# A change to a kernel

A Trainium2 kernel in raw Bass. Each change is traced through the code before it is run; then its result is given, and at the end why.

## The inputs

From the reference program:

~~~python
D_MODEL = 2048
BATCH = 1
SEQ = 256
DEPTH = 1
DEC_BATCH = 8
DEC_SEQ = 1
PAST_LEN = 2048
PAGE_SIZE = 128
A_HEADS = 4
A_DK = 128
A_DV = 128
A_WIDTH = A_HEADS * A_DV
B_HEADS = 8
B_DK = 128
B_DV = 128
B_WIDTH = B_HEADS * B_DV
C_BLOCKS = 8
C_WIDTH = 512
C_BLOCK = C_WIDTH // C_BLOCKS
RG_C = 8.0
CONV_W = 4
MIX_WIDTH = A_WIDTH + B_WIDTH + C_WIDTH
D_FF = -(-8 * D_MODEL // (3 * 256)) * 256
CHUNK = 64
NORM_EPS = 1e-6
L2_EPS = 1e-6
IN_SIZES = (A_HEADS * A_DK, A_HEADS * A_DK, A_WIDTH, A_WIDTH,
            B_HEADS * B_DK, B_HEADS * B_DK, B_WIDTH, B_WIDTH,
            B_HEADS, B_HEADS,
            C_WIDTH, C_WIDTH)
IN_TOTAL = sum(IN_SIZES)
kernel_name = "hybrid_hgrn2_gdn_rglru_decode_step"
~~~

The reference program's inputs, by name, type and shape:

~~~text
x_prompt: float32 [1, 256, 2048]
x_sample: float32 [8, 1, 2048]
state_hgrn: float32 [1, 8, 4, 128, 128]
state_gdn: float32 [1, 8, 8, 128, 128]
state_gdn_conv: float32 [1, 8, 3, 3072]
state_rglru_h: float32 [1, 8, 512]
state_rglru_conv: float32 [1, 8, 3, 512]
ln_mix_pre: float32 [1, 2048]
ln_mix_post: float32 [1, 2048]
ln_ffn_pre: float32 [1, 2048]
ln_ffn_post: float32 [1, 2048]
w_in: float32 [1, 2048, 7184]
w_out: float32 [1, 2048, 2048]
a_lb_logits: float32 [1, 512]
a_norm: float32 [1, 128]
b_conv_w: float32 [1, 4, 3072]
b_A_log: float32 [1, 8]
b_dt_bias: float32 [1, 8]
b_norm: float32 [1, 128]
c_conv_w: float32 [1, 4, 512]
c_conv_b: float32 [1, 512]
c_wa: float32 [1, 8, 64, 64]
c_ba: float32 [1, 512]
c_wx: float32 [1, 8, 64, 64]
c_bx: float32 [1, 512]
c_lam: float32 [1, 512]
w_gate: float32 [1, 2048, 5632]
w_up: float32 [1, 2048, 5632]
w_down: float32 [1, 5632, 2048]
~~~

## The kernel

This version passes the check below. Parts that the changes do not touch are left out, as marked.

~~~python
from contextlib import ExitStack
from math import log
import concourse.bass as bass
from concourse import mybir
F32 = mybir.dt.float32
F32R = mybir.dt.float32r
ALU = mybir.AluOpType
ACT = mybir.ActivationFunctionType
AX = mybir.AxisListType
ds = bass.ds
P = 128
L = 256
NB = 8
T = L + NB
D = 2048
KT = D // P
FF = 5632
FT = FF // P
EPS = 1e-6
CK = 4
CC = 256
RING = 4
AHEAD = RING - 1
# ... lines 24 to 32 left out
OUT_GROUPS, FF_PAIRS, DOWN_GROUPS = 8, 22, 8
# ... lines 34 to 36 left out
DOWN_CH = FT // CK
# ... lines 38 to 40 left out
G_MIX_PRE, G_MIX_POST, G_FFN_PRE, G_FFN_POST, RG_H, C_CONV = 0, 16, 32, 48, 64, 96
B_CONV, C_BIAS, C_BA, C_BX, C_LAM, A_NORM, B_NORM, C_HIST = 112, 208, 212, 216, 220, 224, 225, 226
PCOLS = 322
F_B, F_BETA, F_BETAEXP, F_KEND, F_EEND, F_G = range(6)
SERIES = [1 / 15, 1 / 13, 1 / 11, 1 / 9, 1 / 7, 1 / 5, 1 / 3, 1.0]
def hybrid_layer(nc, x_prompt, x_sample, state_hgrn, state_gdn, state_gdn_conv, state_rglru_h, state_rglru_conv,
# ... lines 47 to 51 left out
    with ExitStack() as ctx:
        at = [16640]
        place = {}
        def put(name, shape, dt=F32, offset=None):
            size = 4
            for s in shape[1:]:
                size *= s
            if offset is None:
                offset = at[0]
                at[0] += -(-size // 32) * 32
            assert offset + size <= 229368, (name, offset + size)
            place[name] = offset
            return nc.alloc_sbuf_tensor_at(name, [*shape], dt, offset=offset)
        def sem(name):
            return ctx.enter_context(nc.semaphore(name))
        xT = put("xT", [P, KT, T])
        act_hi = put("act_hi", [P, KT, T], F32R)
        act_lo = put("act_lo", [P, KT, T], F32R)
# ... lines 70 to 74 left out
        ones = put("ones", [P, P])
        params = put("params", [P, PCOLS])
        consts = put("consts", [P, 4])
        rbc = put("rbc", [P, T])
        ident = masks[:, 0, :]
        eps = consts[:, 0:1]
        overlay = at[0]
        cat_hi = put("cat_hi", [P, KT, T], F32R)
        cat_lo = put("cat_lo", [P, KT, T], F32R)
        qkv = put("qkv", [P, 4, 2, T])
# ... lines 85 to 89 left out
        hist_b = put("hist_b", [P, NB, 3, 24])
# ... lines 91 to 95 left out
        small = put("small", [P, 6, 16])
        S = put("S", [P, 2, 2, P])
        sq = put("sq", [P, 4, T])
        rs = put("rs", [P, 4, T])
        nrm = put("nrm", [P, 2, 2, T])
        oT = put("oT", [P, 2, T])
        nwT = put("nwT", [P, 2, P])
        decay = put("decay", [P, 4, P])
        eb = put("eb", [P, 4, P])
        kb = put("kb", [P, 4, P])
# ... lines 106 to 108 left out
        AT = put("AT", [P, 4, P])
# ... lines 110 to 125 left out
        v_tm = rsv[:, 0:512].rearrange("p (x t) -> p x t", x=4)
        ke_tm = rsv[:, 512:1024].rearrange("p (x t) -> p x t", x=4)
        ca = put("ca", [P, 4, T], offset=place["decay"])
# ... lines 129 to 139 stand in the diff
        bcA = put("bcA", [P, 8], offset=place["decay"] + 3648)
        bcD = put("bcD", [P, 8], offset=place["decay"] + 3680)
        gb = put("gb", [P, 2, 16], offset=place["decay"] + 3712)
        mixg = put("mixg", [P, KT, T], offset=place["decay"])
# ... lines 144 to 146 left out
        after = overlay + 2 * FT * T * 4
# ... lines 148 to 152 left out
        ps = ctx.enter_context(nc.psum_tensor("ps", [P, 8, 512], F32))
# ... lines 154 to 157 left out
        raw_in = [sem(f"raw_in{i}") for i in range(RING)]
        hi_done = sem("hi_done")
        lo_done = sem("lo_done")
        pe_used = sem("pe_used")
        drained = [sem("drained0"), sem("drained1")]
        g_done = sem("g_done")
        raw_q = sem("raw_q")
# ... lines 165 to 173 stand in the diff
            "ks", "qkp", "qk", "us", "sdec", "ub", "sn", "os", "osq", "oss", "oln", "ors", "og", "ohi", "olo",
            "ld", "st")}
        a_ = {n: sem("ha_" + n) for n in (
            "k", "ln", "lf", "b", "d", "ab", "e", "ex", "w", "tr", "tm", "at", "pr", "rd", "fs", "vs", "q")}
        c_ = {n: sem("rg_" + n) for n in ("pre", "r", "prei", "i", "a", "x", "h", "hi", "lo")}
        o_pe = sem("o_pe"); o_sq = sem("o_sq"); o_r = sem("o_r"); o_y = sem("o_y"); o_g = sem("o_g")
        tl_pe = sem("tl_pe"); tl_cp = sem("tl_cp"); tl_out = sem("tl_out"); old_out = sem("old_out")
        o_pool = sem("o_pool")
        gate_act = sem("gate_act"); gate_r = sem("gate_r"); ff_hi = sem("ff_hi")
        y_pe = sem("y_pe"); y_cp = sem("y_cp"); y_out = sem("y_out")
        block = ctx.enter_context(nc.Block())
        @block.sync
        def _(sp):
# ... lines 187 to 191 left out
            def load(c, slot, src, first=False):
                if not first:
                    sp.wait_ge(lo_done, c - RING + 1)
                sp.dma_start(raw[:, slot], src).then_inc(raw_in[slot], 16)
# ... lines 196 to 208 stand in the diff
            sp.dma_start(stage[112:113, 1], a_norm).then_inc(par_in, 16)
            sp.dma_start(stage[113:114, 1], b_norm).then_inc(par_in, 16)
            sp.dma_start(stage[0:96, 2], state_rglru_conv[0].rearrange("b j (k p) -> (b j k) p", p=P)).then_inc(par_in, 16)
            hist = state_gdn_conv[0].rearrange("b j (k p) -> (b j k) p", p=P)
            for n in range(4):
                sp.dma_start(stage[:, 3 + n], hist[P * n:P * n + P, :]).then_inc(par_in, 16)
            sp.dma_start(stage[0:64, 7], hist[512:576, :]).then_inc(par_in, 16)
# ... lines 216 to 224 stand in the diff
            for r in range(A_ROUNDS):
                for q in range(4):
                    in_group(SLOTS * (B_ROUNDS + r) + 4 * q, slice(512 * q + CC * r, 512 * q + CC * r + CC))
# ... lines 228 to 243 left out
            for t in range(3):
                n = P if t < 2 else NB
                dst = y_prompt[0, t * P:(t + 1) * P, :] if t < 2 else y_sample[:, 0, :]
                sp.wait_ge(y_cp, 4 * t + 4)
                sp.dma_start(dst, ytok[0:n, t]).then_inc(y_out, 16)
            sp.wait_ge(y_out, 48)
        @block.gpsimd
        def _(pool):
            steps = [0]
            passed = sem("passed")
            def const(ins):
                ins.then_inc(pool_c, 1)
                steps[0] += 1
                pool.wait_ge(pool_c, steps[0])
# ... lines 258 to 268 left out
            for l in range(1, LEVELS + 1):
# ... lines 270 to 273 left out
                const(pool.affine_select(out=v, in_=v, compare_op=ALU.is_ge, fill=0.0, base=0,
                                         pattern=[[-2 * m, P // (2 * m)], [0, 2 * m]], channel_multiplier=1))
                const(pool.affine_select(out=v, in_=v, compare_op=ALU.is_ge, fill=0.0, base=m - 1,
# ... lines 277 to 283 stand in the diff
                    pool.wait_ge(conv_done, n)
                hv = params[:, C_HIST:C_HIST + 96].rearrange("p (b j k) -> p b j k", j=3, k=4) if is_c else hist_b
                wv = params[:, C_CONV:C_CONV + 16].rearrange("p (j k) -> p j k", k=4) if is_c else \
# ... lines 287 to 373 left out
            def residual_pool(n, src, dst, base):
# ... lines 375 to 380 left out
                pool.tensor_tensor(dst[:, s], xT[:, s], src[:, s], ALU.add).then_inc(o_pool, 1)
# ... lines 382 to 387 left out
        def _(pe):
# ... lines 389 to 402 left out
                    last.then_inc(pe_used, 1)
            def bank_free(par, n):
# ... lines 405 to 447 stand in the diff
                pe.matmul(ps[:, 6, 64:80], upper[:, :], g2, start=True, stop=True)
                pe.matmul(ps[:, 6, 80:96], ones[:, :], g2, start=True, stop=True)
                pe.matmul(ps[:, 6, 128:256], ones[0:8, :], sel[:, :, :, :], start=True, stop=True).then_inc(st_pe, 1)
            def b_step(hp, n):
                if hp == 1:
                    pe.wait_ge(mx["sq"], n + 1)
# ... lines 454 to 471 left out
                if hp == 5:
                    pe.wait_ge(mx["nrm"], 2 * n + 2)
# ... lines 474 to 484 left out
                if hp == 7:
                    pe.wait_ge(mx["kb"], n + 1)
# ... lines 487 to 629 left out
            def round_(r, mixer):
                for pos in range(SLOTS):
                    q = pos // 4
                    if pos % 4 == 0:
                        bank_free(q % 2, 2 * r + q // 2)
# ... lines 635 to 642 stand in the diff
            round_(4, lambda hp: b_step(hp, 3))
            round_(5, lambda hp: a_step(hp, 4, 0))
            round_(6, lambda hp: a_step(hp, 5, 1))
# ... lines 646 to 655 left out
            for s, (g, i) in enumerate(OUT_START):
# ... lines 657 to 660 left out
                if s == 6:
                    pe.wait_ge(c_["lo"], 1)
                chunk(OUT_C0 + s, s % RING, g, 4 * i, KT, cat_hi, cat_lo, begin=4)
                if s == 0:
                    pe.wait_ge(wbd_in, 64)
# ... lines 666 to 671 left out
            for g in range(2, OUT_GROUPS):
                bank_free(g % 2, (OUT_G0 + g) // 2)
                for i in range(4):
# ... lines 675 to 679 left out
                    if g == 2 and i == 3:
# ... lines 681 to 685 left out
                        pe.transpose(ps[0:80, 6, 3 * P:4 * P], tc[:, 0:80], ident).then_inc(tl_pe, 1)
            out_stats(0, 7)
            for n in range(2):
# ... lines 689 to 708 stand in the diff
            out_stats(8, 7)
            for q in range(12):
                t, k0 = q // 4, 4 * (q % 4)
# ... lines 712 to 722 left out
        def _(act):
            def A(out, in_, f=ACT.Copy, **kw):
                return act.activation(out, in_, f, **kw)
            def split(turn, slot, first=False):
                act.wait_ge(raw_in[slot], 16 * turn + 16)
                if not first:
                    act.wait_ge(pe_used, RING * turn + slot - RING + 1)
# ... lines 730 to 776 stand in the diff
                act.wait_ge(pe_used, 4 * g + 4)
            def evac_conv(g, par, n, slot, tail, tile0):
# ... lines 779 to 784 left out
            def silu_conv(n, which, f=ACT.Silu):
                act.wait_ge(conv_done, n + 1)
                A(qkv[:, which, :, 0:L], conv[:, :, 0:L], f).then_inc(silu_done, 1)
                A(qkv[:, which, :, L:T], conv[:, :, L + 3:CW:CONVW], f).then_inc(silu_done, 1)
            def evac_plain(g, par, which, f):
                acc_ready(g)
                A(qkv[:, which], acc(par), f).then_inc(drained[par], 1)
            def b_step(pos, n):
                first = isinstance(n, int) and n == 0
                if pos == 0:
# ... lines 795 to 797 left out
                    A(sq[:, :, :], qkv[:, 0:2].rearrange("p a j t -> p (a j) t"), ACT.Square).then_inc(mx["sq"], 1)
                if pos == 1:
# ... lines 800 to 803 left out
                    A(rs[:, :, :], ps[:, 4:8, 0:T], ACT.Ln, bias=eps).then_inc(mx["ln"], 1)
                    act.wait_ge(mx["ln"], n + 1)
                    A(rs[:, :, :], rs[:, :, :], ACT.Exp, scale=-0.5).then_inc(mx["rs"], 1)
                if pos == 2:
                    act.wait_ge(mx["d"], 2 * n + 1)
                    A(eb[:, :, :], quad(4), ACT.Exp).then_inc(mx["eb"], 1)
                if pos == 3:
                    act.wait_ge(mx["d"], 2 * n + 2)
                    A(decay[:, :, :], decay[:, :, :], ACT.Exp).then_inc(mx["dec"], 1)
# ... lines 813 to 876 left out
            def round_(r, kind, prev, mixer):
                for pos in range(SLOTS):
                    slot, turn = (pos + AHEAD) % RING, (pos + AHEAD) // RING
                    split(4 * r + turn, slot, first=(isinstance(r, int) and r == 0 and pos + AHEAD < RING))
                    q = pos // 4
                    if pos in (4, 8, 12):
                        evac_group(r, kind, q - 1)
                    if prev and pos == 6:
                        act.wait_ge(drained[1], 2 * r)
                        A(qkv[:, 3], qkv[:, 3], ACT.Silu).then_inc(g_done, 1)
                    if kind == "a" and pos == 6:
                        act.wait_ge(drained[0], 2 * r + 1)
                        A(qkv[:, 0], qkv[:, 0], ACT.Silu).then_inc(g_done, 1)
                    if kind == "b" and pos in (6, 10, 14):
                        if not isinstance(r, int) or r > 0:
                            act.wait_ge(mx["nrm"], 2 * r)
                            if pos == 14:
                                act.wait_ge(mx["us"], 6 * r)
                        silu_conv(3 * r + q - 1, q - 1)
                    if kind == "c" and pos in (6, 10):
                        free_qkv(r, q - 1)
                        silu_conv(12 + q - 1, q - 1, ACT.Copy)
                    mixer(pos)
                    if prev and pos == 1:
                        if not isinstance(r, int) or r > 1:
                            act.wait_ge(mx["og"], 2 * r - 2)
                        evac_plain(4 * r - 1, 1, 3, ACT.Copy)
# ... lines 904 to 914 left out
            def free_qkv(r, q):
                n = r - 1
                if n < B_ROUNDS:
                    act.wait_ge(mx["nrm"], 2 * n + 2)
# ... lines 919 to 924 left out
                else:
                    act.wait_ge(a_["tr"], n - B_ROUNDS + 1)
# ... lines 927 to 932 stand in the diff
                round_(r, "b", True, lambda pos: b_step(pos, r - 1))
            round_(4, "a", True, lambda pos: b_step(pos, 3))
            round_(5, "a", True, lambda pos: a_step(pos, 4, 0))
            round_(6, "c", True, lambda pos: a_step(pos, 5, 1))
            def out_evac(g, par, n, k, c_ready, gain, dst):
# ... lines 938 to 942 left out
                A(sqo[:, k % 2], acc(par), ACT.Square).then_inc(o_sq, 1)
# ... lines 944 to 948 left out
            def rg_step(pos):
# ... lines 950 to 952 left out
                if pos == 1:
                    act.wait_ge(c_["r"], 1)
                    for t in range(4):
                        A(nrm[:, t // 2, t % 2], ps[:, 4 + t, 0:T], ACT.Sigmoid,
                          bias=params[:, C_BA + t:C_BA + t + 1]).then_inc(c_["prei"], 1)
                if pos == 2:
                    act.wait_ge(c_["i"], 1)
                    for t in range(4):
                        A(rs[:, t], ps[:, 4 + t, 0:T], ACT.Sigmoid,
                          bias=params[:, C_BX + t:C_BX + t + 1]).then_inc(c_["prei"], 1)
                    act.wait_ge(c_["prei"], 4)
                    act.wait_ge(st_dve, 34)
                    for t in range(4):
                        A(ca[:, t], nrm[:, t // 2, t % 2], ACT.Exp, scale=lamc[:, 0, t:t + 1]).then_inc(c_["a"], 1)
                    for t in range(4):
                        A(cth[:, t], nrm[:, t // 2, t % 2], ACT.Tanh, scale=lamc[:, 1, t:t + 1]).then_inc(c_["a"], 1)
# ... lines 969 to 978 left out
                    g = pos // 4 - 1
                    out_evac(g, g % 2, 0, g, OUT_C0 + 4 * g + 4, G_MIX_POST, mixg)
# ... lines 981 to 990 stand in the diff
            out_norm(0, 4)
            for q in range(4):
# ... lines 993 to 998 left out
                last.then_inc(nz_hi, 1)
# ... lines 1000 to 1002 left out
            def hid_split(g):
                act.wait_ge(drained[1], g + FF_G0 // 2 + 1)
                act.wait_ge(tl_out, 16 * 20)
                A(hid_hi[:, ds(2 * g, 2)], hidF[:, :, :]).then_inc(ff_hi, 1)
            for i in range(8):
                slot, turn = (i + AHEAD) % RING, (i + AHEAD) // RING
                split(FF_C0 // RING + turn, slot)
                if i < 4:
                    A(hF[:, 4 * i:4 * i + 4], xT[:, 4 * i:4 * i + 4], ACT.Square).then_inc(nz_sq, 1)
# ... lines 1012 to 1018 stand in the diff
                for i in range(8):
                    slot, turn = (i + AHEAD) % RING, (i + AHEAD) // RING
                    split(2 * g + FF_C0 // RING + turn, slot)
                    if i == 1:
# ... lines 1023 to 1034 stand in the diff
            out_evac(g - 1, (g - 1) % 2, 8, g - 1, DOWN_C0 + DOWN_CH * g, G_FFN_POST, ffg)
            out_norm(1, 4)
            for q in range(0, 12):
                t, k0 = q // 4, 4 * (q % 4)
                n = P if t < 2 else NB
                act.wait_ge(y_pe, q + 1)
                A(ytok[0:n, t, k0 * P:k0 * P + 512], ps[0:n, q % 4, :]).then_inc(y_cp, 1)
        @block.vector
        def _(dve):
            mul, add, sub = ALU.mult, ALU.add, ALU.subtract
            tt, stt, tsc = dve.tensor_tensor, dve.scalar_tensor_tensor, dve.tensor_scalar
# ... lines 1046 to 1077 stand in the diff
                dve.wait_ge(st_dve, 9)
                dve.wait_ge(bc_in, 32)
# ... lines 1080 to 1086 stand in the diff
                    n[0] += 1
                    dve.wait_ge(st_dve, n[0])
                link(tsc(zz[:, 2, :], zz[:, 1, :], 2.0, None, add))
# ... lines 1090 to 1093 left out
                for c in SERIES[1:-1]:
                    link(stt(zz[:, 4, :], zz[:, 4, :], c, zz[:, 3, :], add, mul))
                link(stt(zz[:, 4, :], zz[:, 4, :], 1.0, zz[:, 2, :], add, mul))
                link(tsc(zz[:, 5, :], zz[:, 0, :], 0.0, None, ALU.max))
# ... lines 1098 to 1104 stand in the diff
                    link(tt(sel[:, i], gt[0:8, 2, c0:c0 + 8].unsqueeze(2).broadcast_to([8, 8, 8]),
                            ident[0:8, 0:8].unsqueeze(1).broadcast_to([8, 8, 8]), mul))
                assert n[0] == 28 + 1, n[0]
                gtv = gt[:, 0:2, :].rearrange("p c (f k j) -> p c f k j", f=2, k=4)
                for c in range(2):
# ... lines 1110 to 1121 stand in the diff
            def link(ins, base=0):
                ins.then_inc(chain, 1)
                chained[0] += 1
                dve.wait_ge(chain, base + chained[0])
# ... lines 1126 to 1145 left out
            def b_step(pos, n):
# ... lines 1147 to 1153 left out
                if pos == 1:
                    dve.wait_ge(mx["rs"], n + 1)
                    rv = rs[:, :, :].rearrange("p (a j) t -> p a j t", a=2)
                    stt(nrm[:, 0], qkv[:, 0], float(P) ** -0.5, rv[:, 0], mul, mul).then_inc(mx["nrm"], 1)
                    tt(nrm[:, 1], qkv[:, 1], rv[:, 1], mul).then_inc(mx["nrm"], 1)
# ... lines 1159 to 1300 left out
            def round_(r, kind, mixer, fin):
                for pos in range(SLOTS):
                    lo(SLOTS * r + pos + AHEAD, (pos + AHEAD) % RING)
                    q = pos // 4
                    if kind == "b" and pos in (4, 8, 12):
                        chained[0] = CV * (q - 1)
                        convolve(3 * r + q - 1, (q - 1) % 2, 3 * CV * r)
                    if kind == "c" and pos in (4, 8):
                        chained[0] = CV * (q - 1)
                        convolve(12 + q - 1, (q - 1) % 2, 12 * CV, params[:, C_BIAS + 2 * (q - 1):C_BIAS + 2 * q])
                    mixer(pos)
# ... lines 1312 to 1321 stand in the diff
                round_(r, "b", lambda pos: b_step(pos, r - 1), (r - 1, 2 * r + 2, B_NORM))
            round_(4, "a", lambda pos: b_step(pos, 3), (3, 10, B_NORM))
            round_(5, "a", lambda pos: a_step(pos, 4, 0), (4, 0, A_NORM))
            round_(6, "c", lambda pos: a_step(pos, 5, 1), (5, 2, A_NORM))
            def rg_step(pos):
                if pos == 2:
# ... lines 1328 to 1330 left out
                    stt(cm[:, :, :], cm[:, :, :], 1.0, cth[:, :, :], add, mul).then_inc(c_["x"], 1)
# ... lines 1332 to 1335 left out
                if pos == 4:
# ... lines 1337 to 1345 left out
                    tt(sq[:, :, L:T], ca[:, :, L:T], h0, mul).then_inc(c_["h"], 1)
                    dve.wait_ge(c_["h"], 2)
                    tt(sq[:, :, L:T], sq[:, :, L:T], cm[:, :, L:T], add).then_inc(c_["h"], 1)
                    dve.wait_ge(c_["h"], 3)
                    dve.wait_ge(drained[1], 14)
                    tt(cm[:, :, :], sq[:, :, :], qkv[:, 2:4].rearrange("p a j t -> p (a j) t"), mul).then_inc(c_["h"], 1)
                    dve.wait_ge(c_["h"], 4)
                    dve.tensor_copy(cat_hi[:, 12:16], cm[:, :, :]).then_inc(c_["hi"], 1)
                    dve.wait_ge(c_["hi"], 1)
                    tt(cat_lo[:, 12:16], cm[:, :, :], cat_hi[:, 12:16].bitcast(F32), sub).then_inc(c_["lo"], 1)
                if pos == 6:
                    dve.tensor_copy(tail_c[:, 11:20, :], sq[:, :, L - 1:T].rearrange("p k t -> p t k")).then_inc(c_["h"], 1)
# ... lines 1358 to 1364 left out
            def scale_quarter(n, q, src):
                s = slice(4 * q, 4 * q + 4)
                tt(src[:, s], src[:, s], rbc[:, :].unsqueeze(1).broadcast_to([P, 4, T]), mul).then_inc(o_g, 1)
            def add_quarter(n, q, src, dst):
                dve.wait_ge(o_g, 3 * n + q + 1)
# ... lines 1370 to 1376 stand in the diff
                last.then_inc(nz_lo, 1)
            dve.wait_ge(o_r, 2)
            dve.wait_ge(drained[1], 18)
# ... lines 1380 to 1388 left out
            def gate_scale(g):
# ... lines 1390 to 1392 left out
                tt(sgate[:, :, :], acc(0), rbc[:, :].unsqueeze(1).broadcast_to([P, 2, T]), mul).then_inc(drained[0], 1)
            def gate_times_r(g):
                dve.wait_ge(gate_act, g + 1)
                tt(sgate[:, :, :], sgate[:, :, :], rbc[:, :].unsqueeze(1).broadcast_to([P, 2, T]), mul).then_inc(gate_r, 1)
            def up_evac(g):
# ... lines 1398 to 1404 stand in the diff
                tt(hid_lo[:, ds(2 * g, 2)], hidF[:, :, :], hid_hi[:, ds(2 * g, 2)].bitcast(F32), sub).then_inc(nz_lo, 1)
            for i in range(8):
                lo(FF_C0 + i + AHEAD, (i + AHEAD) % RING)
# ... lines 1408 to 1414 stand in the diff
            dve.wait_ge(tl_out, 16 * 20)
            with dve.Fori(1, FF_PAIRS) as g:
                for i in range(8):
# ... lines 1418 to 1420 left out
                    if i == 2:
                        hid_lo_(g - 1)
                    if i == 4:
# ... lines 1424 to 1438 stand in the diff
        "b_conv_w", "b_A_log", "b_dt_bias", "b_norm", "c_conv_w", "c_conv_b", "c_wa", "c_ba", "c_wx", "c_bx", "c_lam",
        "w_gate", "w_up", "w_down"]
# ... lines 1441 to 1458 left out
~~~

## The check

Each version is built for the chip and then run in the instruction-level simulator with its race detector on. The run must end, and the outputs must be finite and agree with the reference within bounds. A version can fail by a data race, a semaphore race, a deadlock, NaN or inf, wrong values, a read of memory that it has not written, or a refusal by the build. The simulator fills memory that was never written with NaN and refuses most reads of bytes that still belong to an earlier tile.

## Change 1, to the kernel above

~~~diff
--- before.py
+++ after.py
@@ -129,11 +129,16 @@
         cth = put("cth", [P, 4, T], offset=place["decay"] + 4 * 4 * T)
         cm = put("cm", [P, 4, T], offset=place["decay"] + 8 * 4 * T)
         wbd = put("wbd", [P, 2, 4, P])
-        xtok = put("xtok", [P, 3, D], offset=place["qkv"])
+        xtok = [put("xtok0", [P, D], offset=place["kb"]), put("xtok1", [P, D], offset=place["sq"]),
+                put("xtok2", [P, D], offset=place["AT"])]
+        xn = put("xn", [P, 3, D], offset=place["cat_hi"])
         hF = put("hF", [P, KT, T], offset=place["cat_hi"])
-        stage = put("stage", [P, 8, P], offset=place["u"])
+        stage = put("stage", [P, 8, P], offset=place["nrm"])
         bab = put("bab", [16, T], offset=place["decay"])
-        gw = put("gw", [P, KT, 16], offset=place["cat_lo"])
+        gw = put("gw", [P, KT, 16], offset=place["cat_hi"] + 12 * D)
+        gw_hi = put("gw_hi", [P, KT, 16], F32R, offset=place["cat_hi"] + 12 * D + 1024)
+        gw_lo = put("gw_lo", [P, KT, 16], F32R, offset=place["cat_hi"] + 12 * D + 2048)
+        xss = put("xss", [P, 2, 3], offset=place["decay"] + 3840)
         gt = put("gt", [P, 3, 16], offset=place["decay"] + 2048)
         zz = put("zz", [P, 6, 28], offset=place["decay"] + 2304)
         sel = put("sel", [8, 2, 8, 8], offset=place["decay"] + 3072)
@@ -165,9 +170,12 @@
         hist_in = sem("hist_in")
         conv_done = sem("conv_done")
         silu_done = sem("silu_done")
-        x_in = sem("x_in"); par_in = sem("par_in"); gw_in = sem("gw_in"); bc_in = sem("bc_in"); wbd_in = sem("wbd_in")
+        x_in = [sem(f"x_in{t}") for t in range(3)]
+        x_ss = sem("x_ss"); x_rs = sem("x_rs"); x_n = sem("x_n"); xn_pe = sem("xn_pe"); xn_hi = sem("xn_hi"); xn_lo = sem("xn_lo")
+        raw_pe = sem("raw_pe"); raw_cp = sem("raw_cp"); par0_in = sem("par0_in"); par0_pe = sem("par0_pe")
+        gain_in = sem("gain_in"); gw_s = sem("gw_s"); par_in = sem("par_in"); gw_in = sem("gw_in"); bc_in = sem("bc_in"); wbd_in = sem("wbd_in")
         pool_c = sem("pool_c"); st_pe = sem("st_pe"); st_dve = sem("st_dve"); st_act = sem("st_act")
-        nz_pe = sem("nz_pe"); nz_sq = sem("nz_sq"); nz_r = sem("nz_r"); nz_h = sem("nz_h"); nz_hi = sem("nz_hi"); nz_lo = sem("nz_lo")
+        nz_pe = sem("nz_pe"); nz_sq = sem("nz_sq"); nz_r = sem("nz_r"); nz_hi = sem("nz_hi"); nz_lo = sem("nz_lo")
         mx = {n: sem("mx_" + n) for n in (
             "pair", "sq", "ss", "ln", "rs", "nrm", "bc", "tr", "eb", "kb", "d", "dec", "cau", "tm", "qe", "g", "at",
             "al", "tt", "t1", "t", "x", "xc", "p", "u0", "u0c", "s1", "s1c", "u1", "u1c", "so", "s2", "oc",
@@ -196,13 +204,15 @@
             def in_group(c0, col, first=False):
                 for i in range(4):
                     load(c0 + i, i, w_in_v[:, 4 * i:4 * i + 4, col], first)
+            sp.dma_start(xtok[2][0:NB, :], x_sample[:, 0, :]).then_inc(x_in[2], 16)
             for t in range(2):
-                sp.dma_start(xtok[:, t], x_prompt[0, t * P:(t + 1) * P, :]).then_inc(x_in, 16)
-            sp.dma_start(xtok[0:NB, 2], x_sample[:, 0, :]).then_inc(x_in, 16)
+                sp.dma_start(xtok[t][:, :], x_prompt[0, t * P:(t + 1) * P, :]).then_inc(x_in[t], 16)
             for n, a in enumerate((ln_mix_pre, ln_mix_post, ln_ffn_pre, ln_ffn_post)):
-                sp.dma_start(stage[16 * n:16 * n + 16, 0], a.rearrange("o (k p) -> (o k) p", p=P)).then_inc(par_in, 16)
-            sp.dma_start(stage[64:96, 0], state_rglru_h[0].rearrange("b (k p) -> (b k) p", p=P)).then_inc(par_in, 16)
-            sp.dma_start(stage[96:112, 0], c_conv_w[0].rearrange("j (k p) -> (j k) p", p=P)).then_inc(par_in, 16)
+                sp.dma_start(stage[16 * n:16 * n + 16, 0], a.rearrange("o (k p) -> (o k) p", p=P)).then_inc(par0_in, 16)
+            sp.dma_start(stage[64:96, 0], state_rglru_h[0].rearrange("b (k p) -> (b k) p", p=P)).then_inc(par0_in, 16)
+            sp.dma_start(stage[96:112, 0], c_conv_w[0].rearrange("j (k p) -> (j k) p", p=P)).then_inc(par0_in, 16)
+            b_col = [2048, 3072, 4096, 5120]
+            in_group(0, slice(b_col[0], b_col[0] + CC), first=True)
             sp.dma_start(stage[0:96, 1], b_conv_w[0].rearrange("j (k p) -> (j k) p", p=P)).then_inc(par_in, 16)
             for n, a in enumerate((c_conv_b, c_ba, c_bx, c_lam)):
                 sp.dma_start(stage[96 + 4 * n:100 + 4 * n, 1], a.rearrange("o (k p) -> (o k) p", p=P)).then_inc(par_in, 16)
@@ -216,9 +226,8 @@
             sp.dma_start(gw[:, :, :], w_in_v[:, :, GATE_OFF:GATE_OFF + 16]).then_inc(gw_in, 16)
             sp.dma_start(bcA[:, :], b_A_log.broadcast_to([P, 8])).then_inc(bc_in, 16)
             sp.dma_start(bcD[:, :], b_dt_bias.broadcast_to([P, 8])).then_inc(bc_in, 16)
-            b_col = [2048, 3072, 4096, 5120]
-            for q in range(4):
-                in_group(4 * q, slice(b_col[q], b_col[q] + CC), first=(q == 0))
+            for q in range(1, 4):
+                in_group(4 * q, slice(b_col[q], b_col[q] + CC))
             with sp.Fori(1, B_ROUNDS) as r:
                 for q in range(4):
                     in_group(SLOTS * r + 4 * q, ds(r * CC + b_col[q], CC))
@@ -277,7 +286,6 @@
                                          pattern=[[2 * m, P // (2 * m)], [0, 2 * m]], channel_multiplier=-1))
             pool.dma_start(o_gconv_s[0, :, 0:2, :], state_gdn_conv[0, :, 1:3, :]).then_inc(old_out, 16)
             pool.dma_start(o_rconv_s[0, :, 0:2, :], state_rglru_conv[0, :, 1:3, :]).then_inc(old_out, 16)
-            pool.wait_ge(st_pe, 12)
             const(pool.memset(xraw[:, :, :, 0:3], 0.0))
             def history(n, slot, tile0, is_c=False):
                 if not isinstance(n, int) or n > 0:
@@ -405,43 +413,53 @@
                 if not isinstance(n, int) or n > 0:
                     pe.wait_ge(drained[par], n)
             pe.wait_ge(pool_c, 8)
-            pe.wait_ge(x_in, 48)
-            for q in range(12):
+            pe.wait_ge(par0_in, 6 * 16)
+            pe.transpose(ps[:, 6, 0:112], stage[0:112, 0], ident[0:112, 0:112]).then_inc(par0_pe, 1)
+            def turn_input(q):
+                for k in range(4 * q, 4 * q + 4):
+                    if k >= 4:
+                        pe.wait_ge(xn_lo, k - 3)
+                    for t, n in enumerate((P, P, NB)):
+                        last = pe.transpose(ps[:, 2 + k % 4, t * P:t * P + n], xn[0:n, t, k * P:k * P + P], ident[0:n, 0:n])
+                    last.then_inc(xn_pe, 1)
+            def turn_params():
+                pe.wait_ge(par_in, 13 * 16)
+                pe.wait_ge(gain_in, 1)
+                for i, (n, bank, col) in enumerate(((114, 6, 112), (96, 6, 226), (P, 7, 0), (P, 7, P),
+                                                    (P, 7, 2 * P), (P, 7, 3 * P), (64, 4, 0))):
+                    last = pe.transpose(ps[:, bank, col:col + n], stage[0:n, i + 1], ident[0:n, 0:n])
+                last.then_inc(st_pe, 1)
+            def turn_x(q):
                 t, k0 = q // 4, 4 * (q % 4)
                 n = P if t < 2 else NB
-                if q >= 4:
-                    pe.wait_ge(st_act, q - 3)
+                if q >= 2:
+                    pe.wait_ge(raw_cp, q - 1)
                 for k in range(4):
-                    last = pe.transpose(ps[:, q % 4, k * P:k * P + n],
-                                        xtok[0:n, t, (k0 + k) * P:(k0 + k) * P + P], ident[0:n, 0:n])
-                last.then_inc(st_pe, 1)
-            pe.wait_ge(par_in, 19 * 16)
-            for i, (n, bank, col) in enumerate(((112, 6, 0), (114, 6, 112), (96, 6, 226), (P, 7, 0), (P, 7, P),
-                                                (P, 7, 2 * P), (P, 7, 3 * P), (64, 5, 0))):
-                last = pe.transpose(ps[:, bank, col:col + n], stage[0:n, i], ident[0:n, 0:n])
-            last.then_inc(st_pe, 1)
-            def stats(n, bank):
-                for q in range(4):
-                    stats_quarter(n, bank, q)
-            def stats_quarter(n, bank, q):
-                pe.wait_ge(nz_sq, 4 * n + q + 1)
+                    last = pe.transpose(ps[:, 4 + q % 2, k * P:k * P + n],
+                                        xtok[t][0:n, (k0 + k) * P:(k0 + k) * P + P], ident[0:n, 0:n])
+                last.then_inc(raw_pe, 1)
+            def stats_quarter(q):
+                pe.wait_ge(nz_sq, q + 1)
                 for k in range(4 * q, 4 * q + 4):
-                    last = pe.matmul(ps[:, bank, 0:T], ones[:, :], hF[:, k], start=(k == 0), stop=(k == KT - 1),
+                    last = pe.matmul(ps[:, 5, 0:T], ones[:, :], hF[:, k], start=(k == 0), stop=(k == KT - 1),
                                      skip_group_check=True)
                 if q == 3:
                     last.then_inc(nz_pe, 1)
-            stats(0, 4)
-            pe.wait_ge(gw_in, 16)
-            for k in range(KT):
-                if k % 4 == 0:
-                    pe.wait_ge(nz_h, k // 4 + 1)
-                last = pe.matmul(ps[0:16, 5, 0:T], gw[:, k], hF[:, k], start=(k == 0), stop=(k == KT - 1))
-            last.then_inc(st_pe, 1)
-            pe.wait_ge(st_dve, 7)
-            for t in range(3):
-                n = P if t < 2 else NB
-                last = pe.transpose(ps[0:n, 6, 16 * t:16 * t + 16], bab[0:16, t * P:t * P + n], ident[0:16, 0:16])
-            last.then_inc(st_pe, 1)
+            def gate_columns():
+                pe.wait_ge(gw_s, 2)
+                pe.wait_ge(st_dve, 3)
+                out = ps[0:16, 7, 0:T]
+                for k in range(KT):
+                    pe.matmul(out, gw_hi[:, k], act_hi[:, k], start=(k == 0), stop=False)
+                    pe.matmul(out, gw_hi[:, k], act_lo[:, k], start=False, stop=False)
+                    last = pe.matmul(out, gw_lo[:, k], act_hi[:, k], start=False, stop=(k == KT - 1))
+                last.then_inc(st_pe, 1)
+            def turn_gates():
+                pe.wait_ge(st_dve, 7)
+                for t in range(3):
+                    n = P if t < 2 else NB
+                    last = pe.transpose(ps[0:n, 6, 16 * t:16 * t + 16], bab[0:16, t * P:t * P + n], ident[0:16, 0:16])
+                last.then_inc(st_pe, 1)
             def gating():
                 pe.wait_ge(st_dve, 31)
                 g2 = gt[:, 0:2, 8:16]
@@ -635,8 +653,27 @@
                     for half in range(2):
                         chunk(SLOTS * r + pos, pos % 4, q % 2, 4 * (pos % 4), KT, act_hi, act_lo, half)
                         mixer(2 * pos + half)
-            pe.wait_ge(nz_lo, 4)
-            round_(0, lambda hp: gating() if hp == 13 else None)
+            def mixer0(hp):
+                if hp in (0, 2):
+                    turn_input(2 + hp // 2)
+                if hp in (1, 3, 5):
+                    pe.wait_ge(xn_lo, 2 * hp + 6)
+                if hp == 6:
+                    turn_params()
+                if hp == 7:
+                    gate_columns()
+                if hp == 9:
+                    turn_gates()
+                if hp == 15:
+                    gating()
+                if 18 <= hp < 30:
+                    turn_x(hp - 18)
+            pe.wait_ge(x_n, 3)
+            turn_input(0)
+            turn_input(1)
+            pe.wait_ge(xn_lo, 4)
+            round_(0, mixer0)
+            pe.wait_ge(raw_cp, 12)
             round_(1, lambda hp: b_step(hp, 0))
             with pe.Fori(2, B_ROUNDS) as r:
                 round_(r, lambda hp: b_step(hp, r - 1))
@@ -689,20 +726,22 @@
                 bank_free(n, FF_G0 // 2)
                 for i in range(4):
                     if n == 0:
-                        pe.wait_ge(nz_lo, 5 + i)
+                        pe.wait_ge(nz_lo, 1 + i)
                     chunk(FF_C0 + 4 * n + i, i, n, 4 * i, KT, act_hi, act_lo)
                     if (n, i) >= (0, 2) and (n, i) <= (1, 1):
-                        stats_quarter(1, 5, 4 * n + i - 2)
+                        stats_quarter(4 * n + i - 2)
             with pe.Fori(1, FF_PAIRS) as g:
                 for n in range(2):
                     bank_free(n, g + FF_G0 // 2)
                     for i in range(4):
                         chunk(8 * g + FF_C0 + 4 * n + i, i, n, 4 * i, KT, act_hi, act_lo)
-            pe.wait_ge(nz_lo, 8 + FF_PAIRS)
+            pe.wait_ge(nz_lo, 3 + FF_PAIRS)
             for g in range(DOWN_GROUPS):
                 c0 = DOWN_CH * g
                 bank_free(g % 2, (DOWN_G0 + g) // 2)
                 for i in range(DOWN_CH):
+                    if g == 0 and i == DOWN_CH - 1:
+                        pe.wait_ge(nz_lo, 4 + FF_PAIRS)
                     chunk(DOWN_C0 + c0 + i, (c0 + i) % RING, g % 2, CK * i, FT, hid_hi, hid_lo)
                     if i == 1 and g:
                         out_stats(8, g - 1)
@@ -730,47 +769,52 @@
                 A(w_hi[:, slot], raw[:, slot]).then_inc(hi_done, 1)
             def ln_exp_tables():
                 act.preload_act_table_set("natural_log_exp_and_others")
-            for q in range(12):
-                t, k0 = q // 4, 4 * (q % 4)
-                n = P if t < 2 else NB
-                act.wait_ge(st_pe, q + 1)
-                A(xT[:, k0:k0 + 4, t * P:t * P + n], ps[:, q % 4, :].rearrange("p (k t) -> p k t", k=4)[:, :, 0:n])\
-                    .then_inc(st_act, 1)
-            for i in range(AHEAD):
-                split(0, i, first=True)
-            def rms(n):
+            ln_exp_tables()
+            for i, (t, n) in enumerate(((2, NB), (0, P), (1, P))):
+                act.wait_ge(x_in[t], 16)
+                A(xn[0:n, t], xtok[t][0:n, :], ACT.Square, accum_out=xss[0:n, 0, t:t + 1]).then_inc(x_ss, 1)
+                if i == 0:
+                    act.wait_ge(pool_c, 4)
+                act.wait_ge(x_ss, 3 * i + 1)
+                A(xss[0:n, 1, t:t + 1], xss[0:n, 0, t:t + 1], ACT.Ln, scale=1.0 / D, bias=eps[0:n]).then_inc(x_ss, 1)
+                act.wait_ge(x_ss, 3 * i + 2)
+                A(xss[0:n, 1, t:t + 1], xss[0:n, 1, t:t + 1], ACT.Exp, scale=-0.5).then_inc(x_ss, 1)
+            act.wait_ge(gain_in, 1)
+            for q in range(4):
+                if q < AHEAD:
+                    split(0, q, first=True)
+                for k in range(4 * q, 4 * q + 4):
+                    act.wait_ge(xn_pe, k + 1)
+                    A(act_hi[:, k], ps[:, 2 + k % 4, 0:T], scale=params[:, G_MIX_PRE + k:G_MIX_PRE + k + 1]).then_inc(xn_hi, 1)
+            act.wait_ge(gw_in, 16)
+            A(gw_hi[:, :, :], gw[:, :, :]).then_inc(gw_s, 1)
+            def rms():
                 ln_exp_tables()
-                act.wait_ge(nz_pe, n + 1)
-                A(rbc[:, :], ps[:, 4 + n, 0:T], ACT.Ln, scale=1.0 / D, bias=eps).then_inc(nz_r, 1)
-                act.wait_ge(nz_r, 2 * n + 1)
+                act.wait_ge(nz_pe, 1)
+                A(rbc[:, :], ps[:, 5, 0:T], ACT.Ln, scale=1.0 / D, bias=eps).then_inc(nz_r, 1)
+                act.wait_ge(nz_r, 1)
                 A(rbc[:, :], rbc[:, :], ACT.Exp, scale=-0.5).then_inc(nz_r, 1)
-            act.wait_ge(pool_c, 8)
-            for q in range(4):
-                act.wait_ge(st_act, 9 + q)
-                A(hF[:, 4 * q:4 * q + 4], xT[:, 4 * q:4 * q + 4], ACT.Square).then_inc(nz_sq, 1)
-            rms(0)
-            for q in range(4):
-                act.wait_ge(nz_h, q + 1)
-                A(act_hi[:, 4 * q:4 * q + 4], hF[:, 4 * q:4 * q + 4]).then_inc(nz_hi, 1)
             def gating():
                 act.wait_ge(st_dve, 10)
                 A(zz[:, 1, :], zz[:, 0, :], ACT.Abs).then_inc(st_act, 1)
-                act.wait_ge(st_act, 13)
+                act.wait_ge(st_act, 1)
                 A(zz[:, 1, :], zz[:, 1, :], ACT.Exp, scale=-1.0).then_inc(st_act, 1)
                 act.wait_ge(bc_in, 32)
                 A(bcA[:, :], bcA[:, :], ACT.Exp).then_inc(st_act, 1)
                 act.wait_ge(st_dve, 10)
                 A(gt[:, :, 0:8], gt[:, :, 0:8], ACT.Sigmoid).then_inc(st_act, 1)
-                act.wait_ge(st_pe, 16)
+            def gating_table():
+                act.wait_ge(st_pe, 4)
                 A(gb[:, :, :], ps[:, 6, 64:96].rearrange("p (a b) -> p a b", a=2)).then_inc(st_act, 1)
                 A(sgates[:, 0], ps[:, 6, 128:192].rearrange("p (k j) -> p k j", k=4), ACT.Exp).then_inc(st_act, 1)
                 A(sgates[:, 1], ps[:, 6, 192:256].rearrange("p (k j) -> p k j", k=4)).then_inc(st_act, 1)
-                act.wait_ge(st_act, 17)
+                act.wait_ge(st_act, 5)
                 by_chunk = gb[:, :, :].rearrange("p a (c k j) -> p a c k j", c=2, k=4)
                 for c in range(2):
                     gv = gates[:, :, :, c:4:2]
                     A(gv[:, F_EEND], by_chunk[:, 1, c], ACT.Exp).then_inc(st_act, 1)
                     A(gv[:, F_BETAEXP], by_chunk[:, 0, c], ACT.Exp).then_inc(st_act, 1)
+            def gating_end():
                 act.wait_ge(st_dve, 33)
                 A(gates[:, F_KEND], gates[:, F_KEND], ACT.Exp).then_inc(st_act, 1)
             def acc_ready(g):
@@ -927,6 +971,10 @@
             def mixer0(pos):
                 if pos == 5:
                     gating()
+                if pos == 9:
+                    gating_table()
+                if pos == 10:
+                    gating_end()
             round_(0, "b", False, mixer0)
             round_(1, "b", True, lambda pos: b_step(pos, 0))
             with act.Fori(2, B_ROUNDS) as r:
@@ -981,10 +1029,8 @@
             g = OUT_GROUPS - 1
             out_evac(g, g % 2, 0, g, OUT_C0 + 4 * g + 4, G_MIX_POST, mixg)
             def out_norm(n, bank):
+                ln_exp_tables()
                 act.wait_ge(o_pe, 8 * n + 8)
-                if n == 0:
-                    act.wait_ge(nz_lo, 4)
-                ln_exp_tables()
                 A(rbc[:, :], ps[:, bank, 0:T], ACT.Ln, scale=1.0 / D, bias=eps).then_inc(o_r, 1)
                 act.wait_ge(o_r, 2 * n + 1)
                 A(rbc[:, :], rbc[:, :], ACT.Exp, scale=-0.5).then_inc(o_r, 1)
@@ -1012,7 +1058,7 @@
                 if i == 5:
                     act.wait_ge(o_y, 3)
                     act.wait_ge(o_pool, 2)
-                    rms(1)
+                    rms()
                 if i == 7:
                     gate_silu(0)
             with act.Fori(1, FF_PAIRS) as g:
@@ -1023,12 +1069,13 @@
                         hid_split(g - 1)
                     if i == 5:
                         gate_silu(g)
-            hid_split(FF_PAIRS - 1)
             for g in range(DOWN_GROUPS):
                 for i in range(DOWN_CH):
                     c = DOWN_CH * g + i + AHEAD
                     if DOWN_C0 + c < CHUNKS:
                         split((DOWN_C0 + c) // RING, c % RING)
+                    if g == 0 and i == 1:
+                        hid_split(FF_PAIRS - 1)
                     if i == 0 and g:
                         out_evac(g - 1, (g - 1) % 2, 8, g - 1, DOWN_C0 + DOWN_CH * g, G_FFN_POST, ffg)
             g = DOWN_GROUPS
@@ -1046,32 +1093,39 @@
             def lo(c, slot):
                 dve.wait_ge(hi_done, c + 1)
                 tt(w_lo[:, slot], raw[:, slot], w_hi[:, slot].bitcast(F32), sub).then_inc(lo_done, 1)
-            def normalise():
-                dve.wait_ge(nz_r, 2)
-                for q in range(4):
-                    for k in range(4 * q, 4 * q + 4):
-                        g = params[:, G_MIX_PRE + k:G_MIX_PRE + k + 1]
-                        last = stt(hF[:, k], xT[:, k], g, rbc[:, :], mul, mul)
-                    last.then_inc(nz_h, 1)
-                for q in range(4):
-                    dve.wait_ge(nz_hi, q + 1)
-                    s = slice(4 * q, 4 * q + 4)
-                    tt(act_lo[:, s], hF[:, s], act_hi[:, s].bitcast(F32), sub).then_inc(nz_lo, 1)
-            dve.wait_ge(st_pe, 13)
-            dve.tensor_copy(params[:, :], ps[:, 6, 0:PCOLS]).then_inc(st_dve, 1)
-            hv = hist_b[:, :, :, :].rearrange("p b j k -> p (b j k)")
-            dve.tensor_copy(hv[:, 0:512], ps[:, 7, :]).then_inc(st_dve, 1)
-            dve.tensor_copy(hv[:, 512:576], ps[:, 5, 0:64]).then_inc(st_dve, 1)
-            for i in range(3):
-                dve.memset(small[:, i, :], 0.0).then_inc(st_dve, 1)
-            dve.wait_ge(st_dve, 3)
-            for i in range(AHEAD):
-                lo(i, i)
-            normalise()
-            dve.wait_ge(st_pe, 14)
-            dve.tensor_copy(bab[:, :], ps[0:16, 5, 0:T]).then_inc(st_dve, 1)
+            for i, (t, n) in enumerate(((2, NB), (0, P), (1, P))):
+                dve.wait_ge(x_ss, 3 * i + 3)
+                tsc(xn[0:n, t], xtok[t][0:n, :], xss[0:n, 1, t:t + 1], None, mul).then_inc(x_n, 1)
+                if i == 0:
+                    dve.wait_ge(par0_pe, 1)
+                    dve.tensor_copy(params[:, 0:112], ps[:, 6, 0:112]).then_inc(gain_in, 1)
+            dve.wait_ge(gain_in, 1)
+            for q in range(4):
+                if q < AHEAD:
+                    lo(q, q)
+                for k in range(4 * q, 4 * q + 4):
+                    dve.wait_ge(xn_hi, k + 1)
+                    stt(act_lo[:, k], ps[:, 2 + k % 4, 0:T], params[:, G_MIX_PRE + k:G_MIX_PRE + k + 1],
+                        act_hi[:, k].bitcast(F32), mul, sub).then_inc(xn_lo, 1)
+            dve.wait_ge(gw_s, 1)
+            tt(gw_lo[:, :, :], gw[:, :, :], gw_hi[:, :, :].bitcast(F32), sub).then_inc(gw_s, 1)
+            def parameters():
+                dve.wait_ge(st_pe, 1)
+                dve.tensor_copy(params[:, 112:PCOLS], ps[:, 6, 112:PCOLS]).then_inc(st_dve, 1)
+                hv = hist_b[:, :, :, :].rearrange("p b j k -> p (b j k)")
+                dve.tensor_copy(hv[:, 0:512], ps[:, 7, :]).then_inc(st_dve, 1)
+                dve.tensor_copy(hv[:, 512:576], ps[:, 4, 0:64]).then_inc(st_dve, 1)
+                for i in range(3):
+                    dve.memset(small[:, i, :], 0.0).then_inc(st_dve, 1)
+                dve.wait_ge(st_dve, 3)
+            def residual_copy(q):
+                t, k0 = q // 4, 4 * (q % 4)
+                n = P if t < 2 else NB
+                dve.wait_ge(raw_pe, q + 1)
+                dve.tensor_copy(xT[:, k0:k0 + 4, t * P:t * P + n],
+                                ps[:, 4 + q % 2, :].rearrange("p (k t) -> p k t", k=4)[:, :, 0:n]).then_inc(raw_cp, 1)
             def gating():
-                dve.wait_ge(st_pe, 15)
+                dve.wait_ge(st_pe, 3)
                 dve.wait_ge(pool_c, 8)
                 dve.tensor_copy(gt[:, 0:2, :], ps[:, 6, 0:32].rearrange("p (a b) -> p a b", a=2)).then_inc(st_dve, 1)
                 dve.tensor_copy(gt[0:NB, 2, :], ps[0:NB, 6, 32:48]).then_inc(st_dve, 1)
@@ -1080,7 +1134,7 @@
                 z = zz[:, 0, 0:24].rearrange("p (a b) -> p a b", a=3)
                 tt(z, gt[:, :, 8:16], bcD[:, :].unsqueeze(1).broadcast_to([P, 3, 8]), add)
                 tsc(zz[:, 0, 24:28], params[:, C_LAM:C_LAM + 4], -1.0, None, mul).then_inc(st_dve, 1)
-                dve.wait_ge(st_act, 14)
+                dve.wait_ge(st_act, 2)
                 n = [10]
                 def link(ins):
                     ins.then_inc(st_dve, 1)
@@ -1098,7 +1152,7 @@
                 link(stt(zz[:, 4, :], zz[:, 4, :], 2.0, zz[:, 5, :], mul, add))
                 link(tsc(lamc[:, 1, :], zz[:, 4, 24:28], 8.0, None, mul))
                 link(tsc(lamc[:, 0, :], zz[:, 4, 24:28], -8.0, None, mul))
-                dve.wait_ge(st_act, 16)
+                dve.wait_ge(st_act, 4)
                 sp_ = zz[:, 4, 0:24].rearrange("p (a b) -> p a b", a=3)
                 link(stt(gt[:, :, 8:16], sp_, -1.0, bcA[:, :].unsqueeze(1).broadcast_to([P, 3, 8]), mul, mul))
                 for i, c0 in enumerate((8, 0)):
@@ -1110,12 +1164,13 @@
                     gv = gates[:, :, :, c:4:2]
                     dve.tensor_copy(gv[:, F_BETA], gtv[:, c, 0])
                     link(dve.tensor_copy(gv[:, F_G], gtv[:, c, 1]))
-                dve.wait_ge(st_act, 23)
+            def gating_table():
+                dve.wait_ge(st_act, 11)
                 gbv = gb[:, :, :].rearrange("p a (c k j) -> p a c k j", c=2, k=4)
                 for c in range(2):
                     gv = gates[:, :, :, c:4:2]
                     dve.tensor_copy(gv[:, F_B], gbv[:, 0, c])
-                    link(tt(gv[:, F_KEND], gbv[:, 1, c], gbv[:, 0, c], sub))
+                    tt(gv[:, F_KEND], gbv[:, 1, c], gbv[:, 0, c], sub).then_inc(st_dve, 1)
                 tt(gates[:, F_BETAEXP], gates[:, F_BETAEXP], gates[:, F_BETA], mul).then_inc(st_dve, 1)
             chain = sem("dve_chain")
             chained = [0]
@@ -1312,10 +1367,20 @@
                     if pos == 15 and fin is not None:
                         finish(*fin)
             def mixer0(pos):
+                if pos == 3:
+                    parameters()
+                if pos == 4:
+                    dve.wait_ge(st_pe, 2)
+                    dve.tensor_copy(bab[:, :], ps[0:16, 7, 0:T]).then_inc(st_dve, 1)
                 if pos == 5:
                     gating()
+                if pos == 9:
+                    gating_table()
+                if pos >= 10:
+                    residual_copy(2 * pos - 20)
+                    residual_copy(2 * pos - 19)
             round_(0, "b", mixer0, None)
-            dve.wait_ge(st_act, 24)
+            dve.wait_ge(st_act, 12)
             dve.wait_ge(st_dve, 34)
             round_(1, "b", lambda pos: b_step(pos, 0), (0, 4, B_NORM))
             with dve.Fori(2, B_ROUNDS) as r:
@@ -1370,7 +1435,7 @@
                 s = slice(4 * q, 4 * q + 4)
                 tt(dst[:, s], xT[:, s], src[:, s], add).then_inc(o_y, 1)
             def input_lo(q):
-                dve.wait_ge(nz_hi, 5 + q)
+                dve.wait_ge(nz_hi, 1 + q)
                 for k in range(4 * q, 4 * q + 4):
                     last = stt(act_lo[:, k], xT[:, k], params[:, G_FFN_PRE + k:G_FFN_PRE + k + 1],
                                act_hi[:, k].bitcast(F32), mul, sub)
@@ -1398,7 +1463,7 @@
                 dve.wait_ge(gate_r, g + 1)
                 dve.wait_ge(pe_used, 8 * g + FF_C0 + 8)
                 if not isinstance(g, int) or g > 0:
-                    dve.wait_ge(nz_lo, g + 8)
+                    dve.wait_ge(nz_lo, g + 4)
                 tt(hidF[:, :, :], sgate[:, :, :], acc(1), mul).then_inc(drained[1], 1)
             def hid_lo_(g):
                 dve.wait_ge(ff_hi, g + 1)
@@ -1408,7 +1473,7 @@
                 if i == 0:
                     input_lo(3)
                 if i == 5:
-                    dve.wait_ge(nz_r, 4)
+                    dve.wait_ge(nz_r, 2)
                     gate_scale(0)
                 if i == 7:
                     gate_times_r(0)
@@ -1424,15 +1489,16 @@
                         gate_scale(g)
                     if i == 6:
                         gate_times_r(g)
-            up_evac(FF_PAIRS - 1)
-            hid_lo_(FF_PAIRS - 1)
             for c in range(AHEAD, DOWN_GROUPS * DOWN_CH):
                 lo(DOWN_C0 + c, c % RING)
+                if c == AHEAD:
+                    up_evac(FF_PAIRS - 1)
+                if c == AHEAD + 2:
+                    hid_lo_(FF_PAIRS - 1)
             dve.wait_ge(o_r, 4)
             dve.wait_ge(drained[1], 44)
             for q in range(3):
                 scale_quarter(1, q, ffg)
-            for q in range(3):
                 add_quarter(1, q, ffg, ffg)
 _INS = ["x_prompt", "x_sample", "state_hgrn", "state_gdn", "state_gdn_conv", "state_rglru_h", "state_rglru_conv",
         "ln_mix_pre", "ln_mix_post", "ln_ffn_pre", "ln_ffn_post", "w_in", "w_out", "a_norm",
~~~

### Trace

1. Hunks in order.
- Overlays: `xtok` becomes three tiles at `kb`, `sq`, `AT`; new `xn`, `gw_hi`, `gw_lo` and the moved `gw` over `cat_hi`/`cat_lo`; `stage` moves to `nrm`; `xss` at `decay`+3840.
- Semaphores: `x_in[3]`, `x_ss`, `x_n`, `xn_pe/hi/lo`, `raw_pe/cp`, `par0_in/pe`, `gain_in`, `gw_s`; `nz_h` goes.
- SP: x and first parameters, then chunks 0 to 3, then the rest.
- Pool: `st_pe` 12 wait removed.
- PE: `turn_input` (banks 2-5), `turn_params` (6, 7, 4), `turn_x` (4, 5), `gate_columns` (7), all but the start inside round 0; `nz_lo` waits rebased; DOWN starts one pair early.
- ACT: per-token statistics, `act_hi` from PSUM, gating split in three, `rms()`, table preload moved, last `hid_split` moved.
- DVE: `xn`, `act_lo`, `parameters`, `residual_copy`, split gating, rebased waits, last `up_evac`/`hid_lo_` moved, final scale/add loops merged.

2. Overlay bytes. `xn` is 3*2048*4 = 24576 = `12 * D`. `gw`, `gw_hi`, `gw_lo` take 1024 each and end at 27648, inside the 33792 of `cat_hi` plus `cat_lo`. `xtok1` takes 8192 of `sq`+`rs` = 8448. `stage` takes 4096 of `nrm` = 4224. `gb` ends at 3712+128 = 3840, where `xss` (24 bytes) starts, below `kb` at 4096. `xtok0` needs 8192 from `kb`; three buffers stand between `kb` and `AT` in lines 106 to 108, which are left out. Three of 2048 bytes would end it exactly at `AT`. The buffers under `xtok2` beyond `AT` are also left out.

3. Do the statistics order properly? ACT writes junk squares to `xn` and the sum to `xss`, `x_ss` 1, 4, 7; Ln waits 3i+1, Exp waits 3i+2. DVE waits 3i+3 before overwriting `xn`. ACT is the only incrementer and is strict FIFO. `eps` is read after `pool_c` 4; the constants' order is left out. Rows 0:8 only are used for t=2, in every read.

4. Start-up cycle? DVE after its first `xn` waits `par0_pe` 1. PE issues that transpose after `pool_c` 8 and `par0_in` 96 (4+1+1 DMAs), before `pe.wait_ge(x_n, 3)`. DVE then increments `gain_in`, which ACT waits for. No cycle.

5. `turn_input`: k=0..3 fill banks 2..5. k=4 waits `xn_lo` 1, k=15 waits 12. ACT reads bank 2+k%4 after `xn_pe` k+1; DVE reads the same bank only after `xn_hi` k+1; PE rewrites only after DVE. No two engines share a bank at once. The `stt` has one PSUM input and one SBUF input, legal for VectorE.

6. Does the first group read activations early? Chunk 0 needs tiles 0-3: `xn_lo` 4. Chunk 1 (hp 2) follows hp 1's wait for 8. Chunk 2 follows hp 3's wait for 12, chunk 3 hp 5's wait for 16. `turn_input(2)` and `(3)` are issued at hp 0 and 2, before those waits. DVE's `lo(0..2)` need `split(0, 0..2)`, which ACT issues in the same quarters. Group 1, which may use banks 2 and 3, begins at chunk 4, after `xn_lo` 16.

7. Parameters. `par_in`: 1+4+2+1+4+1 = 13 DMAs, matching 13*16. Stage 1 rows 0:114 are all filled; columns 1..7 match sizes 114, 96, four of 128, 64. PE waits `gain_in` 1 before rewriting bank 6, and bank 4 was drained at `xn_lo` 16. DVE at pos 3 copies banks 6, 7, 4, giving `st_dve` 1..3, then memsets to 6. `gate_columns` waits `st_dve` 3 before it overwrites bank 7.

8. Is `gw` split before use? ACT makes `gw_s` 1 after `gw_in`, DVE waits 1 and makes 2, PE waits 2. The product is hi*hi+hi*lo+lo*hi, so only the small lo*lo term is lost. Operands are F32R on both sides; output is 264 columns, one bank.

9. Deadlock in round 0? PE hp 7 waits DVE pos 3, where `lo(6)` needs `split` of chunk 6 at `pe_used` 3: already met. DVE pos 4 convolves group 0 first, which ACT evacuates at `pe_used` 4, incremented by chunk 3 before hp 7's mixer. Then `bab` gives `st_dve` 7, releasing hp 9. DVE pos 5 needs `st_pe` 3 from hp 9, and `lo(8)` needs `pe_used` 5, incremented before hp 9's mixer. Closed.

10. Gating counts. `st_pe`: 1 params, 2 columns, 3 gates, 4 gating. `st_act`: Abs 1, Exp 2, bcA 3, Sigmoid 4, bank 6 copies 5-7, four Exps 8-11, KEND 12. DVE waits 2, 4, 11, 12; ACT waits 1 and 5. `st_dve`: links end at 29, two copies 31, KEND 32 and 33, BETAEXP 34. PE at hp 15 waits 31. ACT pos 10 waits 33 from DVE pos 9, which needs 11 from ACT pos 9. Dropping `link` around KEND is harmless: the `tt` reads `gbv`, not the F_B column just written.

11. `turn_x`: hp 18..29, banks 4+q%2. q=2 at hp 20 waits `raw_cp` 1. DVE pos 10 copies q=0 and 1, from hp 18 and 19; its `lo(13)` needs `pe_used` 10, given by chunk 9 before hp 19's mixer. At the end, DVE pos 15 copies q=10, 11 from hp 28, 29, and its `lo(18)` needs `pe_used` 15. At q=4, PE waits `raw_cp` 3 from DVE pos 11, while `lo(14)` needs only chunk 10. No cycle. For t=2 the copy reads only the 8 written columns. `raw_cp` 12 is waited before round 1 reuses banks 4-7.

12. Could round 1 overwrite `xtok1` before its transposes end? ACT's first `sq` write follows `split` of chunk 19, whose `act.wait_ge(pe_used, 16)` comes after hp 29 in PE order, and the Trainium skill ("TensorE: Matmul & The Clock Gate") says MATMULs complete in program order. DVE has itself waited `raw_pe` 12. Pool's step code is left out.

13. Pool's removed wait protected `xtok` at `qkv`, 24576 bytes reaching past `qkv`. `xtok` is gone from there and `xn` ends inside `cat_lo`, so the memset of `xraw` touches none of the printed new tiles.

14. FF rebasing. `nz_lo` is now 4 from `input_lo` and 22 from pairs: 26. PE waits 1+i; DVE `up_evac(g)` waits g+4, that is 4 plus g earlier pairs. `nz_r` 2, `nz_hi` 1+q and `nz_sq` q+1 follow the removed first pass. `rms` keeps bank 5.

15. DOWN start. PE waits 25, so tiles 0..41 are ready; tiles 42, 43 belong to chunk 10 (4*10..43), guarded by 26. DVE: `lo(3)`, `up_evac(21)`, `lo(4)`, `lo(5)`, `hid_lo_(21)`. ACT: splits 3, 4, then `hid_split(21)`, which needs `up_evac(21)`, then split 5. Split 4 needs only DOWN chunk 0 used, which reads tiles 0-3. No cycle, and group 1 still waits for `drained[1]`.

16. Final loop: `scale_quarter(1, q)` makes `o_g` 4+q; `add_quarter` waits 3+q+1. Equal for q=0, 1, 2. Preloading the table earlier in `out_norm` precedes a Ln with no other function between; the removed `nz_lo` 4 counted the deleted first pass.

17. Weighing. No printed line yields a fault. The remaining risk is the size of the buffers left out between `kb` and `AT` and after `AT`, and whether `eps` is set by `pool_c` 4. The riskiest printed new access is ACT's round 1 write to `sq` over `xtok1`, closed by `pe_used` 16. A pass is forecast.

Verdict before the run: it passes the check (chance of passing: 79 in 100).

### Result

The version passed the check.

## Why change 1 passed

A near version failed with a data race:

~~~text
PsumBankConflict: PSUM bank conflict (core 0): PE WRITE(ps) and the earlier DVE READ(ps) both use PSUM bank 4, partitions 0-31, and nothing orders them: the earlier instruction is DVE instruction #114 and engine PE is only synchronized with DVE instructions through #112.
Prior Instruction I-10116 : DVE TensorCopy wait:S[raw_pe]>=11 out=[dt.float32@xT_49_set+2368:[[4224, 128], [264, 4], [1, 8]]] in=[dt.float32@ps_set+2048:[[4096, 128], [128, 4], [1, 8]]]  update:S[raw_cp]++1
[cut]
~~~

From that version to this one:

~~~diff
--- before.py
+++ after.py
@@ -674,4 +674,5 @@
             pe.wait_ge(xn_lo, 4)
             round_(0, mixer0)
+            pe.wait_ge(raw_cp, 12)
             round_(1, lambda hp: b_step(hp, 0))
             with pe.Fori(2, B_ROUNDS) as r:
~~~

The tightest place is the hand-over of PSUM banks 4 and 5 at the end of round 0. `turn_x(10)` and `turn_x(11)` run at hp 28 and 29 and write banks 4 and 5. DVE's `residual_copy(10)` and `residual_copy(11)` read them at pos 15. PE's last own wait on those copies is `raw_cp` 10, inside `turn_x(11)`, which covers the copies only up to q=9. Round 1's `b_step` then has PE fill banks 4 to 7, which ACT reads as `ps[:, 4:8, 0:T]`. Its printed wait, `mx["sq"]`, comes from ACT and says nothing of DVE's last two copies.

`pe.wait_ge(raw_cp, 12)` before `round_(1, ...)` closes this: all twelve copies are complete. The near version differs by that line alone. Its message names a DVE TensorCopy with `wait:S[raw_pe]>=11` on bank 4, which is q=10 (8 columns, t=2). PE is synchronized only through DVE #112, the read is #114. #112 is likely the q=9 copy, with `lo(18)` between. The PE instruction is not identified; likely it is the round 1 statistics write.

The rule is the bank rule of the Trainium skill ("PSUM — Partial Sum Buffer"): two engines on one bank and quadrant must be ordered. The message enforces it.

On a chip. No chip run of this version is shown, and a pass in the simulator leaves that open.

The trace in hindsight. The forecast was right. Step 11 decided it: it recounted the `raw_cp` and `pe_used` waits and named `raw_cp` 12 as the guard before "round 1 reuses banks 4-7", which is exactly what the near version lacks. Step 17 ranked the `sq` write over `xtok1` as riskiest, while the near run broke at the guard of step 11. Steps 2, 3, 12 and 13 rested partly on left-out lines: the buffers between `kb` and `AT` and beyond `AT`, the order of the Pool constants behind `pool_c` 4, Pool's step code and the place of `xraw`. For this program the pass settles those doubts in the simulator only.

To carry over. When transposes are moved into a running round and alternate over PSUM banks that the next round reuses, count which copies the last in-loop wait covers, and check that the final two are waited for before the banks are written again.
